# A change to a kernel

A Trainium2 kernel in raw Bass. Each change is traced through the code before it is run; then its result is given, and at the end why.

## The inputs

From the reference program:

~~~python
D_MODEL = 1024
BATCH = 1
SEQ = 512
DEPTH = 2
EPS = 1e-6
D_FF = 4 * D_MODEL
N_EVEN = (DEPTH + 1) // 2
N_ODD = DEPTH // 2
CHUNK = 128
BLOCK_Q = 128
REL_BUCKETS = 32
REL_MAX_DIST = 128
N_BIAS_HEADS = 8
SSD_D_INNER = D_MODEL
SSD_HEAD_DIM = 64
SSD_HEADS = SSD_D_INNER // SSD_HEAD_DIM
SSD_GROUPS = 4
SSD_STATE = 128
SSD_CONV = 4
SSD_CONV_CH = SSD_D_INNER + 2 * SSD_GROUPS * SSD_STATE
DIFF_HEADS = N_BIAS_HEADS
DIFF_HEAD_DIM = D_MODEL // (2 * DIFF_HEADS)
DIFF_QK = DIFF_HEADS * 2 * DIFF_HEAD_DIM
DIFF_V = DIFF_HEADS * 2 * DIFF_HEAD_DIM
EVEN_SPLITS = (SSD_D_INNER, SSD_CONV_CH, SSD_HEADS, DIFF_QK, DIFF_QK, DIFF_V)
EVEN_IN = sum(EVEN_SPLITS)
EVEN_MIX = SSD_D_INNER + DIFF_V
RET_HEADS = 4
RET_QK_DIM = 128
RET_V_DIM = 256
ROPE_BASE = 10000.0
SWA_HEADS = N_BIAS_HEADS
SWA_KV_HEADS = 2
SWA_HEAD_DIM = 64
WINDOW = 128
ODD_IN = sum(ODD_SPLITS)
ODD_MIX = RET_HEADS * RET_V_DIM + SWA_HEADS * SWA_HEAD_DIM
HEAD_DIM = 64
N_GDN = 6
N_NSA = 6
N_NSA_KV = 2
def setup_inputs(seed=0):
    out = dict(first_inputs(seed))
    for name, value in second_inputs(seed + 1).items():
        if name != "x":
            out[name + "_2"] = value
    return out
def setup_inputs(seed=0):
    import zlib
    import numpy as np
    out = dict(_drawn_inputs(seed))
    spreads = {}
    factors = {'e_conv_b': 5.192,
     'e_D': 8.0,
     'o_sinks': 8.0,
     'ln_mix_2': 6.505,
     'gdn_norm_2': 23.199,
     'nsa_pe_k_2': 8.0,
     'nsa_norm_2': 64.0,
     'sb_norm_2': 64.0,
     'ln_ffn_2': 8.0,
     'ln_ple_2': 64.0,
     'ple_norm_2': 184.601,
     'ln_final_2': 170.0,
     'nsa_pe_v_2': 8.0}
    for name, (base, spread) in spreads.items():
        noise = np.random.default_rng([zlib.crc32(name.encode()), seed]).standard_normal(out[name].shape)
        drawn = base * np.exp(spread * noise) if base else spread * noise
        out[name] = jnp.asarray(drawn.astype(out[name].dtype))
    for name, factor in factors.items():
        out[name] = (out[name] * factor).astype(out[name].dtype)
    return out
~~~

## The kernel

This version passes the check below. Parts that the changes do not touch are left out, as marked.

~~~python
from contextlib import ExitStack, contextmanager
import numpy as np
import concourse.bass as bass
from concourse import mybir
P = 128
F32 = mybir.dt.float32
F32R = mybir.dt.float32r
I32 = mybir.dt.int32
ACT = mybir.ActivationFunctionType
ALU = mybir.AluOpType
AX = mybir.AxisListType.X
D = 1024
DT = D // P
S = 512
TC = S // P
# ... lines 16 to 28 left out
def stage(nc, names):
    with ExitStack() as ctx:
        sems = [ctx.enter_context(nc.semaphore(n)) for n in names.split()]
        with nc.Block() as block:
            yield (block, *sems)
        clear_all(nc, sems)
        nc.all_engine_barrier()
# ... lines 36 to 68 left out
    def sbuf(self, name, shape):
        return self.stack.enter_context(self.k.sbuf(name, shape))
    def psum(self, name, shape):
        return self.stack.enter_context(self.k.psum(name, shape))
    def semaphores(self, lane, names):
        made = [self.stack.enter_context(self.nc.semaphore(f"{lane}_{name}")) for name in names.split()]
        self.held += made
        return made
    def lane(self, begin, length):
        self.lanes.append(Lane(begin, length))
        return self.lanes[-1]
# ... lines 80 to 86 left out
                def _(sp):
                    weave(sp, self.threads("sync"))
                @block.tensor
                def _(pe):
                    weave(pe, self.threads("tensor"))
                @block.vector
                def _(dve):
                    weave(dve, self.threads("vector"))
                @block.scalar
                def _(act):
                    weave(act, self.threads("scalar"))
                @block.gpsimd
                def _(pool):
                    weave(pool, self.threads("gpsimd"))
# ... lines 101 to 144 left out
        self.at = {}
# ... lines 146 to 148 left out
    def sbuf(self, name, shape, dtype=F32):
        return self.nc.sbuf_tensor(self.unique(name), shape, dtype)
    def psum(self, name, shape):
        return self.nc.psum_tensor(self.unique(name), shape, F32)
# ... lines 153 to 156 left out
def bias_window(rows, head, heads, at, width, n=S + P):
# ... lines 158 to 168 left out
    acc, rstd = scratch[:, 0:2 * D], scratch[:, 3 * D:3 * D + S]
    at = 2 * D
    vec_rows = scratch[:, at:at + 3 * P].rearrange("p (g n) -> p g n", g=3)
    at = 3 * D + S
    tab = scratch[0:REL_BUCKETS, at:at + HEADS + S]
    values, near = scratch[0:HEADS, at + 2 * S:at + 3 * S + P], scratch[0:HEADS, 6 * D:6 * D + BAND + P]
    at = 5 * D + S
# ... lines 176 to 197 left out
        lane = r.lane(0.0, 1.0)
# ... lines 199 to 229 left out
                nc.tensor.transpose(banks[:, 7, g * P:g * P + n], vec_rows[0:n, g, :], k.at["ident"][0:n, 0:n]).then_inc(vec_turned, 1)
# ... lines 231 to 235 left out
                    last = nc.tensor.transpose(banks[:, f % 6, c * P:(c + 1) * P], x_rows[:, c, f * P:(f + 1) * P], k.at["ident"])
# ... lines 237 to 305 left out
def modulation_lane(k, r, lane, name, a, blocks, ring, acc, time_of, taken):
    nc = k.nc
    w = modulation_rows(a)
    U, B, CHUNKS = ring.shape[1], acc.shape[1], len(blocks) * DT
# ... lines 310 to 327 left out
    def _(dve):
        for n in range(CHUNKS):
            b, c = divmod(n, DT)
            slot, total = ring[:, n % U, :], acc[:, b % B, :]
# ... lines 332 to 344 left out
        for (s, part), wait in zip(blocks, done):
# ... lines 346 to 352 left out
def shift_lane(k, r, lane, name, gain, shift, rstd, temp, split=True):
# ... lines 354 to 356 left out
    def _(act):
        for f in range(DT):
            yield 0.8 + 1.4 * f
            act.wait_ge(scaled, f + 1)
            nc.scalar.activation(k.h_hi[:, f, :].bitcast(F32R), temp[:, f, :], ACT.Identity, bias=shift(f)).then_inc(hi_done, 1)
# ... lines 362 to 382 left out
def norm_into(k, gain, shift=None, whole=None):
# ... lines 384 to 408 left out
        def _(pe):
            for f in range(DT):
                pe.wait_ge(squared, f + 1)
                last = nc.tensor.matmul(stat[:, :], k.at["ones"], hT[:, f, :], start=(f == 0), stop=(f == DT - 1))
            last.then_inc(stat_done, 1)
# ... lines 414 to 423 left out
def inverse_root(k, act, out, log, total, scale, log_done, nth=1):
    nc = k.nc
    nc.scalar.activation(log, total, ACT.Ln, bias=k.at["eps"][0:log.shape[0], :], scale=scale).then_inc(log_done, 1)
    act.wait_ge(log_done, nth)
    return nc.scalar.activation(out, log, ACT.Exp, scale=-0.5)
def copy_out(nc, engine, dst, src, scale=None):
# ... lines 430 to 438 left out
def norm_lane(k, r, lane, gain, hT, log_ms, rstd, stat, shift=None):
    nc = k.nc
    (squared, stat_done, log_done, rstd_done, scaled, hi_done, h_ready) = r.semaphores(
        "input", "squared stat_done log_done rstd_done scaled hi_done h_ready")
# ... lines 443 to 458 left out
    def _(pe):
        yield 0.1
        for f in range(DT):
            pe.wait_ge(squared, f + 1)
            last = nc.tensor.matmul(stat, k.at["ones"], hT[:, f, :], start=(f == 0), stop=(f == DT - 1))
        last.then_inc(stat_done, 1)
# ... lines 465 to 482 left out
    def __init__(self, kind, load, at, width, out, chunks=(), scale=None, tile=0, func=None, moving=None, ready=(), each=()):
        self.kind, self.load, self.at, self.width, self.out = kind, load, at, width, out
# ... lines 485 to 488 left out
def items_lane(k, r, lane, w, ranges, items, h_ready, ring, w_hi, w_lo, banks, tap=None, bias=None, quick=False):
# ... lines 490 to 495 left out
    parts = [(n, j) for n in range(len(ranges)) for j in range(n_parts[n])]
# ... lines 497 to 508 left out
        at = part % HELD * P
# ... lines 510 to 516 left out
        before = items[users[part - HELD][-1]]
# ... lines 518 to 585 left out
    def _(act):
        steps = [(split_time(part), 0, part) for part in range(len(parts))]
        for m, item in enumerate(items):
            end = item.begin + item.length
# ... lines 590 to 615 left out
    def _(dve):
        steps = [(split_time(part) + 0.1, 0, part) for part in range(len(parts))]
        for m, item in enumerate(items):
            end = item.begin + item.length
# ... lines 620 to 643 left out
def ssd_steps_lane(k, r, early, lane, a, decays, rows, tmp, dt_t, stat, dt_ready):
    nc = k.nc
    H = SSD_HEADS
    n = TC * H
    dt, dt_a, eacs, to_end, total = (decays[:, i, :] for i in range(5))
    v, mag, u, w1, corr, neg = (tmp[:, i, :] for i in range(6))
    (rows_in, turn_done, step, neg_a, d_copied, exp_done, log_done, exact_done, dt_done, sum_done, steps_ready) = r.semaphores(
        "steps", "rows_in turn_done step neg_a d_copied exp_done log_done exact_done dt_done sum_done steps_ready")
# ... lines 652 to 656 left out
    def _(sp):
        for i, name in enumerate(("e_dt_bias", "e_A_log", "e_D")):
            sp.dma_start(rows[:, i, :], a[name][0].partition_broadcast(P)).then_inc(rows_in, 16)
        yield 0.0
# ... lines 661 to 664 left out
            last = nc.tensor.transpose(stat[:, c * H:(c + 1) * H], dt_t[0:H, c * P:(c + 1) * P], k.at["ident"][0:H, 0:H])
# ... lines 666 to 717 left out
def scan_lane(k, r, lane, xbc, z, decays, scratch, banks, waits, ROUND):
    nc = k.nc
    H, G, R, N = SSD_HEADS, SSD_G, SSD_HEADS // SSD_G, SSD_HEADS * SSD_P
    dt, dt_a, eacs, to_end, total = (decays[:, i, :] for i in range(5))
    x_rows, x_dt, x_end, y, state = (scratch[:, i * N:(i + 1) * N].rearrange("p (h d) -> p h d", h=H) for i in range(5))
    at = 5 * N
# ... lines 724 to 768 left out
                last = nc.tensor.transpose(two(0)[:, f * P:(f + 1) * P], xbc[:, f, here(c)], k.at["ident"])
            last.then_inc(x_turned, 1)
            for g in range(G):
                last = nc.tensor.transpose(banks[:, 2, g * P:(g + 1) * P], xbc[:, DT + g, here(c)], k.at["ident"])
# ... lines 773 to 782 left out
                nc.tensor.matmul(banks[:, 4 + g % 2, :], k.at["after"], steps[:, g % 2, :, :], start=True, stop=True).then_inc(seg_done, 1)
# ... lines 784 to 812 left out
                last = nc.tensor.transpose(two(0)[:, f * P:(f + 1) * P], y[:, 2 * f:2 * f + 2, :].rearrange("p h d -> p (h d)"), k.at["ident"])
# ... lines 814 to 898 left out
BAND = 2 * P
# ... lines 900 to 906 left out
def diff_lane(k, r, lane, qT, kT, v_rows, v_ready, neg_lam, out_gain, mixT, banks, bias_kept, BEGIN, UNIT):
# ... lines 908 to 912 left out
    sq, rstd = r.sbuf("diff_sq", [P, S]), r.sbuf("diff_rstd", [P, S])
    logits, turned, out_ps, stat = banks[:, 0:2, :], banks[:, 2, :], banks[:, 3:5, :], banks[:, 5, :]
    (bias_in0, bias_in1, logit_done, shifted, exp_done, recip_done, lam_done, scaled, mixed, turn_done, turn_out, pv_done, sq_done,
     stat_done, log_done, rstd_done, head_done) = r.semaphores(
# ... lines 917 to 962 left out
                    last = nc.tensor.transpose(turned[:, b * P:(b + 1) * P], probs[:, n % DEEP_D, 0, b * P:(b + 1) * P], k.at["ident"])
# ... lines 964 to 1011 left out
    def _(act):
# ... lines 1013 to 1018 left out
        for time, what, n in in_time(steps):
# ... lines 1020 to 1030 left out
            elif what == "exp":
                _, _, keys, _ = unit(n)
                p = n % DEEP_D
                for m in range(2):
                    act.wait_ge(shifted, 2 * n + m + 1)
                    nc.scalar.activation(probs[:, p, m, 0:keys], probs[:, p, m, 0:keys], ACT.Exp, scale=-1.0, bias=neg_max[:, p, m:m + 1],
                                         accum_out=sums[:, p, m:m + 1]).then_inc(exp_done, 1)
# ... lines 1038 to 1047 left out
    def __init__(self, kind, source, tiles, width=COLS, rows=False, evac=None, moving=None, ready=None, pieces=1, gap=0.0, after=None, conv=None, owner=None):
        self.kind, self.source, self.tiles, self.width, self.rows = kind, source, tiles, width, rows
        self.evac, self.moving, self.ready, self.pieces, self.gap, self.after, self.conv = evac, moving, ready, pieces, gap, after, conv
# ... lines 1051 to 1070 left out
        self.rstd, self.y0 = (r.sbuf(name, [P, S])[:, :] for name in ("rstd", "y0"))
# ... lines 1072 to 1076 left out
        at = begin
        before = 0
# ... lines 1079 to 1084 left out
        self.end = at
# ... lines 1086 to 1091 left out
        before = self.holder(n, q)
# ... lines 1093 to 1095 left out
def weights_lane(ch, lane):
# ... lines 1097 to 1099 left out
    def _(sp):
        for n, b in enumerate(blocks):
# ... lines 1102 to 1109 left out
            whole = slot[:, 0:b.tiles * (D if b.kind == "down" else b.width)].rearrange("p (c n) -> p c n", c=b.tiles)
# ... lines 1111 to 1127 left out
    def _(dve):
        for n, b in enumerate(blocks):
            for q in range(b.quarters):
                yield ch.split_time(n, q) + 1.1
                dve.wait_ge(ch.hi_done, b.before + q + 1)
                keep_lo(nc, b.held(ch.w_lo, q), b.part(ch.ring[:, n % 2, :], q), b.held(ch.w_hi, q)).then_inc(ch.lo_done, 1)
def up_lane(ch, lane, name, numbers, first_set, finish_dst=None, owner=None, hooks={}):
# ... lines 1135 to 1159 left out
    def bank(b, j):
        return out[:, 4 * b.set + j, :]
# ... lines 1162 to 1164 left out
    def _(pe):
        for i, b in enumerate(blocks):
            for q in range(b.quarters):
                hi, lo = b.held(ch.w_hi, q), b.held(ch.w_lo, q)
                for j in range(b.js):
# ... lines 1170 to 1177 left out
                    if j == 0 and q == b.quarters - 1 and i in hooks:
                        for wait in blocks[i - 1].leaves:
                            pe.wait_ge(*wait)
                        for n, item in enumerate(hooks[i]):
                            for wait in item.ready:
                                pe.wait_ge(*wait)
                            for c in range(DT):
                                total = nc.tensor.matmul(out[:, 4 - 4 * b.set, n * DT + c:n * DT + c + 1], item.moving[:, c * P:(c + 1) * P],
# ... lines 1186 to 1300 left out
    def _(act):
        for i, b in enumerate(blocks):
            yield slot_time(i)
            for wait in source_ready(i) + slots(i)[2]:
                act.wait_ge(*wait)
            keep_hi(nc, slots(i)[0][:, 0:b.tiles, :], source_of(i)).then_inc(m_hi_done, 1)
    @lane.vector
    def _(dve):
        for i, b in enumerate(blocks):
            yield slot_time(i) + (1.9 if i else 1.8)
            dve.wait_ge(m_hi_done, i + 1)
            keep_lo(nc, slots(i)[1][:, 0:b.tiles, :], source_of(i), slots(i)[0][:, 0:b.tiles, :]).then_inc(m_lo_done, 1)
    return y_done
def residual_lane(ch, lane, name, last, y_done, temp, post=None, partial=None):
    k, nc, out = ch.k, ch.k.nc, ch.out
    T0, group = last.begin + last.length, last.quarter / 2
    (added, pool_added, y0_kept, squared, stat_done, log_done, rstd_done, built) = ch.r.semaphores(
        name, "added pool_added y0_kept squared stat_done log_done rstd_done built")
# ... lines 1319 to 1322 left out
        def _(dve):
            for f in range(DT):
                yield y_end(f) + 0.2
                dve.wait_ge(y_done, f + 1)
                nc.vector.tensor_tensor(k.xT[:, f, :], out[:, f, :], k.xT[:, f, :], ALU.add).then_inc(added, 1)
# ... lines 1328 to 1360 left out
    def _(pool):
        for f in on_pool:
            yield built_time(f) + 0.8
            pool.wait_ge(built, f + 1)
            nc.gpsimd.tensor_tensor(k.xT[:, f, :], k.xT[:, f, :], temp[:, f, :], ALU.add).then_inc(pool_added, 1)
# ... lines 1366 to 1378 left out
    def _(pe):
        for f in range(DT):
            yield y_end(f) + 2.0
            pe.wait_ge(squared, f + 1)
            total = nc.tensor.matmul(out[:, 0, :], k.at["ones"], temp[:, f, :], start=(f == 0), stop=(f == DT - 1))
        total.then_inc(stat_done, 1)
    return ready, [built_time(f) + (2.2 if f in on_pool else 1.9) for f in range(DT)]
def chain_norm_lane(ch, lane, name, added, times, temp, stat, gain, shift=None):
    k, nc = ch.k, ch.k.nc
    T1 = times[-1] + 2.4
    (squared, stat_done, log_done, rstd_done, scaled, hi_done, h_ready) = ch.r.semaphores(
        name, "squared stat_done log_done rstd_done scaled hi_done h_ready")
# ... lines 1391 to 1408 left out
    def _(pe):
        for f in range(DT):
            yield times[f] + 1.1
            pe.wait_ge(squared, f + 1)
            total = nc.tensor.matmul(stat, k.at["ones"], temp[:, f, :], start=(f == 0), stop=(f == DT - 1))
        total.then_inc(stat_done, 1)
        for _ in range(WARM):
# ... lines 1416 to 1434 left out
def even_mixer(k, a, tiles):
# ... lines 1436 to 1438 left out
    with k.sbuf("lam_cols", [P, 2]) as lam_cols, nc.semaphore("bias_kept") as bias_kept:
# ... lines 1440 to 1473 left out
        at, placed = BEGIN, []
# ... lines 1475 to 1486 left out
        freed, silu_done, _ = items_lane(k, r, r.lane(0.0, 1.0), w, ranges, items, h_ready, ring, w_hi, w_lo, item_banks,
                                         lambda j, i: k.vec[:, 64 + 16 * i + j:64 + 16 * i + j + 1],
                                         bias=lambda j: k.vec[:, P + 96 + j:P + 97 + j], quick=True)
        taken += [left(freed, m) for m, item in enumerate(items) if item.kind == "sums"]
        gains_lane(k, r.lane([item for item in items if item.kind == "sums"][-1].begin + 4.0, 0.0), blocks, taken)
# ... lines 1492 to 1500 left out
        def _(act):
            nc.scalar.preload_act_table_set(EXP_LN_SET)
            yield 0.0
# ... lines 1504 to 1515 left out
        items, at = values + outs, 6.0
# ... lines 1517 to 1521 left out
        freed, _, item_done = items_lane(k, r, r.lane(0.0, 1.0), sources, ranges, items, None, ring, w_hi, w_lo, item_banks, quick=True)
# ... lines 1523 to 1525 left out
        def _(act):
            act.wait_ge(item_done, v_last + 1)
            for f in range(DT):
                yield 1.3 * f
                keep_hi(nc, k.h_hi[:, f, :], ssd[:, f, :]).then_inc(ssd_hi, 1)
        @split.vector
        def _(dve):
            for f in range(DT):
                yield 0.8 + 1.3 * f
                dve.wait_ge(ssd_hi, f + 1)
                keep_lo(nc, k.h_lo[:, f, :], ssd[:, f, :], k.h_hi[:, f, :]).then_inc(ssd_lo, 1)
# ... lines 1537 to 1561 left out
    def _(pe):
        for j in range(2 * RET_H):
            yield STEP_T * j
            if j >= 2:
                pe.wait_ge(cross_done, j - 1)
            nc.tensor.matmul(banks[:, j % 2, :], k.at["swap_128"], qkT[:, j, :], start=True, stop=True).then_inc(swap_done, 1)
    @lane.gpsimd
    def _(pool):
        for j in range(2 * RET_H):
            yield STEP_T * j + 1.0
            pool.wait_ge(swap_done, j + 1)
            nc.gpsimd.tensor_tensor(qkT[:, j, :], qkT[:, j, :], cos, ALU.mult).then_inc(cos_done, 1)
# ... lines 1574 to 1588 left out
def retention_lane(k, r, lane, qkT, v_rows, gT, table, table_in, gammas, rotated, banks, BEGIN, ROUND):
# ... lines 1590 to 1596 left out
    out, sq, rstd = r.sbuf("ret_out", [P, 2, 2 * H, P]), r.sbuf("ret_sq", [P, 2 * H, P]), r.sbuf("ret_rstd", [P, H, P])
    score_ps, turned, out_ps, new_ps = (banks[:, b, :] for b in range(4))
# ... lines 1599 to 1625 left out
                    last = nc.tensor.transpose(turned[:, h * P:(h + 1) * P], qkT[:, H + h, here(c)], k.at["ident"])
# ... lines 1627 to 1732 left out
def window_lane(k, r, lane, a, sqT, k_dup, v_rows, mix, cos_done, banks, BEGIN, ROUND):
# ... lines 1734 to 1739 left out
    logits, turned, out_ps = banks[:, 0:2, 0:BAND], banks[:, 2, :].rearrange("p (u n) -> p u n", u=2), banks[:, 3, :]
# ... lines 1741 to 1750 left out
    def _(sp):
        yield -1.0
        sp.dma_start(band[:, 0:2, :], bias_window(k.window_rows, 0, 2, 0, BAND, BAND + P)).then_inc(first_in, 16)
        sp.dma_start(sinks[:, :], a["o_sinks"][0].partition_broadcast(P)).then_inc(sinks_in, 16)
        sp.dma_start(band[:, 2:HEADS, :], bias_window(k.window_rows, 2, HEADS - 2, 0, BAND, BAND + P)).then_inc(band_in, 16)
# ... lines 1756 to 1776 left out
                        last = nc.tensor.transpose(turned[:, u, b * P:(b + 1) * P], probs[:, i % 2, u, s, b * P:(b + 1) * P], k.at["ident"])
# ... lines 1778 to 1857 left out
    def _(pool):
        yield 0.0
        pool.wait_ge(sinks_in, 16)
        nc.gpsimd.tensor_scalar(neg_sinks[:, :], sinks[:, :], -1.0, None, ALU.mult).then_inc(sinks_turned, 1)
# ... lines 1862 to 1870 left out
        def _(sp):
            yield 0.0
            sp.dma_start(table[:, :], a["ret_table"][:, 2 * S:]).then_inc(table_in, 16)
# ... lines 1874 to 1913 left out
    return down_lane(ch, lane, name, [b.number for b in blocks],
                     lambda i: (*halves[i % 2], [blocks[i - 2].frees[3]] if i >= 2 else []),
                     lambda i: tiles[:, 4 * i:4 * i + 4, :], lambda i: [], lambda f: [])
def hidden_down(ch, lane, name, k, ups, downs, firsts, hidden, spare, finished, spare_free=()):
# ... lines 1918 to 1924 left out
    return down_lane(ch, lane, name, [b.number for b in downs], slot, lambda i: hidden[:, firsts[i]:firsts[i] + downs[i].tiles, :],
                     lambda i: [(finished, firsts[i] + downs[i].tiles)], bank_ready)
def even_tail(k, a, tiles, kv_dup, sv_turned, sv_rows):
    nc = k.nc
    w_in = a["o_w_in"][0]
    temp = tiles[:, DT:2 * DT, :]
    qkT, rows, gT, sqT = tiles[:, 0:DT, :], tiles[:, DT:2 * DT, :].rearrange("p f n -> p (f n)").rearrange("p (c n) -> p c n", c=TC), \
        tiles[:, 2 * DT:3 * DT, :], tiles[:, 28:32, :]
    def feat(dst, at, scale=None):
# ... lines 1934 to 1937 left out
        for at in (0, 64):
# ... lines 1939 to 1941 left out
    with Region(k) as r:
        spare = (r.sbuf("spare_hi", [P, 2, S]), r.sbuf("spare_lo", [P, 2, S]))
        outs, _ = down_blocks(a["e_w_out"][0][D:2 * D], (4, 4))
# ... lines 1945 to 1976 left out
        closing = r.lane(ch.end + 3.0, 1.0)
        sv_done, turns_in = r.semaphores("closing", "sv_done turns_in")
        @closing.sync
        def _(sp):
            sp.wait_ge(mlp_done, DT)
            sp.dma_start(tiles[:, 24:26, :], a["ret_table"][:, 0:2 * S].rearrange("p (f n) -> p f n", f=2)).then_inc(turns_in, 16)
            sp.wait_ge(turns_in, 16)
            yield 1.0
        @closing.scalar
        def _(act):
            nc.scalar.preload_act_table_set(EXP_LN_SET)
            yield 1.0
        @closing.tensor
        def _(pe):
            pe.wait_ge(*ins[-1].leaves[1])
            for c in range(TC):
                turn = nc.tensor.transpose(ch.out[:, 3, c * P:(c + 1) * P], sv_turned[:, c * P:(c + 1) * P], k.at["ident"])
            turn.then_inc(sv_done, 1)
            yield 1.0
        @closing.vector
        def _(dve):
            dve.wait_ge(sv_done, 1)
            nc.vector.tensor_copy(sv_rows, ch.out[:, 3, :].rearrange("p (c n) -> p c n", c=TC))
            yield 1.0
def odd_tail(k, a, tiles):
    with Region(k) as r:
        spare = (r.sbuf("spare_hi", [P, 2, S]), r.sbuf("spare_lo", [P, 2, S]))
        temp = tiles[:, 0:DT, :]
# ... lines 2005 to 2023 left out
V_MIX, V_GCONV, V_FFN, V_PLE, V_PLEN, V_PEK, V_PEV, V_GN, V_NN, V_SN, V_FIN, V_FCONV = 0, 8, 44, 52, 60, 68, 84, 100, 101, 102, 103, 111
# ... lines 2025 to 2051 left out
    def _(sp):
        for n, (g, at, count, col, width, src) in enumerate(rows):
            yield BEGIN + 2.0 * n
            sp.dma_start(k.vec_rows[at:at + count, g, col:col + width], src).then_inc(rows_in, 16)
    @lane.tensor
    def _(pe):
        yield BEGIN + 120.0
        pe.wait_ge(rows_in, 16 * len(rows))
# ... lines 2060 to 2064 left out
    def _(pe):
        at = 0
        for g in range(3):
            n = used[g]
            last = nc.tensor.transpose(bank[:, at:at + n], k.vec_rows[0:n, g, :], k.at["ident"][0:n, 0:n])
            at += n
        last.then_inc(vec_turned, 1)
        yield 0.0
    @lane.vector
    def _(dve):
        dve.wait_ge(vec_turned, 1)
        nc.vector.tensor_copy(k.vec2[:, 0:sum(used)], bank[:, 0:sum(used)]).then_inc(vec_out, 1)
        dve.wait_ge(vec_out, 1)
        yield 0.0
    @lane.scalar
    def _(act):
        yield 10.0
        act.wait_ge(vec_out, 1)
# ... lines 2083 to 2096 left out
    def _(sp):
        yield BEGIN - 20.0
        sp.dma_start(pos_int, a["positions_2"][0].partition_broadcast(P)).then_inc(pos_in, 16)
        yield BEGIN + 90.0
        sp.wait_ge(cos_done, 1)
        sp.wait_ge(signed, 1)
        sp.dma_start(k.turn_rows, table[:, :, :]).then_inc(kept, 16)
    @lane.tensor
    def _(pe):
        yield BEGIN + 150.0
        pe.wait_ge(kept, 16)
# ... lines 2108 to 2143 left out
    def _(act):
        yield BEGIN + 52.0
        act.wait_ge(step, 12)
        nc.scalar.activation(table[:, 1, :], ang, ACT.Sin).then_inc(sin_done, 1)
        nc.scalar.activation(table[:, 0, :], turns, ACT.Sin).then_inc(cos_done, 1)
        nc.scalar.preload_act_table_set(EXP_LN_SET)
# ... lines 2150 to 2162 left out
    def _(sp):
        yield 0.5
        for i, name, landed in ((0, "k", k_in), (1, "v", v_in)):
            rows = layer_of(a[f"nsa_cmp_{name}_w1_2"], l).rearrange("(m p) c -> p m c", p=P)
            sp.dma_start(w1[:, i, :, :], rows).then_inc(landed, 16)
        for i, name in enumerate(("k", "k", "v")):
            sp.dma_start(w2[:, i, :], layer_of(a[f"nsa_cmp_{name}_w2_2"], l)).then_inc(w2_in, 16)
# ... lines 2170 to 2210 left out
    def _(act):
        yield 22.0
        act.wait_ge(pe_out, 1)
        for i in range(2):
            nc.scalar.activation(by_group(hid[:, i, :]), by_group(hid_ps[i][:, 0:COLUMNS - 1])[:, :, 0:N_CMP], ACT.Silu,
                                 bias=pe_cols[:, i:i + 1]).then_inc(act_done, 1)
# ... lines 2217 to 2315 left out
def sparse_lane(k, r, lane, nq, ks2, kw2, vs_rows, vw_rows, cmp_out, gates, mixT, tile_out):
# ... lines 2317 to 2322 left out
    logits, turned, out_ps = r.psum("sparse_logits", [P, 2, S]), r.psum("sparse_turned", [P, 2, S]), r.psum("sparse_out", [P, S])
# ... lines 2324 to 2402 left out
    def _(act):
        def exps(n):
# ... lines 2405 to 2408 left out
            nc.scalar.activation(at, at, ACT.Exp, scale=-1.0, bias=neg_max[:, p:p + 1],
                                 accum_out=sums[:, p:p + 1]).then_inc(exp_done, 1)
# ... lines 2411 to 2422 left out
def stick_lane(k, r, lane, sq, sk, sv_rows, mixT, head_out, banks, out_ps, space, items_out, pairs_done, bank_free):
# ... lines 2424 to 2436 left out
    def _(pe):
# ... lines 2438 to 2452 left out
        for n in range(N_SB):
            at, t = head(n)
            for b in range(TC):
# ... lines 2456 to 2465 left out
                last.then_inc(sum_done, 1)
# ... lines 2467 to 2479 left out
    def _(dve):
# ... lines 2481 to 2489 left out
        for n in range(N_SB):
# ... lines 2491 to 2494 left out
            for b in range(TC):
                yield share(n + 0.1 + 0.08 * b)
                dve.wait_ge(sum_done, n * TC + b + 1)
# ... lines 2498 to 2527 left out
def head_norm_lane(k, r, lane, tiles, total_scale, banks, free_banks, space):
    nc = k.nc
    squares, log_ms, rstd = (space[:, i * 2 * S:(i + 1) * 2 * S].rearrange("p (u n) -> p u n", u=2) for i in range(3))
    gated = [j for j in range(len(tiles)) if tiles[j][2] is not None]
    (gate_done, squared, stat_done, log_done, rstd_done, normed) = r.semaphores(
# ... lines 2533 to 2536 left out
    def _(act):
        for j, (x, gain, gate, ready) in enumerate(tiles):
# ... lines 2539 to 2545 left out
            nc.scalar.activation(squares[:, j % 2, :], x, ACT.Square).then_inc(squared, 1)
# ... lines 2547 to 2550 left out
            inverse_root(k, act, rstd[:, j % 2, :], log_ms[:, j % 2, :], banks[:, j % 2, :], total_scale, log_done, j + 1).then_inc(rstd_done, 1)
    @lane.tensor
    def _(pe):
        for j in range(len(tiles)):
# ... lines 2555 to 2557 left out
            else:
                pe.wait_ge(rstd_done, j - 1)
            pe.wait_ge(squared, j + 1)
            nc.tensor.matmul(banks[:, j % 2, :], k.at["ones_64"], squares[:, j % 2, :], start=True, stop=True).then_inc(stat_done, 1)
    @lane.vector
    def _(dve):
        for j, (x, gain, _, _) in enumerate(tiles):
            yield share(j + 0.9)
            dve.wait_ge(rstd_done, j + 1)
            nc.vector.scalar_tensor_tensor(x, x, gain, rstd[:, j % 2, :], ALU.mult, ALU.mult).then_inc(normed, 1)
    @lane.gpsimd
    def _(pool):
        for j in gated:
            yield share(j + 0.95)
            pool.wait_ge(normed, j + 1)
            pool.wait_ge(gate_done, 1)
            nc.gpsimd.tensor_tensor(tiles[j][0], tiles[j][0], tiles[j][2], ALU.mult)
    return gate_done
def attention_region(k, a, l, nq, kc2, vc2, ks2, kw2, vs_rows, vw_rows, gates, sq, sk, sv_rows, gz, mixT):
    nc = k.nc
    w = layer_of(a["w_in_2"], l)
    with Region(k) as r:
        tile_out, head_out = r.semaphores("mixed", "tile_out head_out")
# ... lines 2581 to 2615 left out
        def _(act):
            nc.scalar.activation(gz[:, :, :], gz[:, :, :], ACT.Silu).then_inc(gate_done, 1)
            nc.scalar.preload_act_table_set(EXP_LN_SET)
            yield 0.0
def gdn_steps_lane(k, r, early, lane, a, l, ab, g, beta, beta_eg, to_end, gates, rows, tmp, sums, freed):
    nc = k.nc
    H = N_GDN
    n = TC * H
    rate = tmp[:, 3, 0:H]
    (rows_in, step, rate_done, exp_done, log_done, sum_done, eg_done, end_done, beta_done, steps_ready) = r.semaphores(
# ... lines 2626 to 2632 left out
    def _(sp):
        sp.dma_start(rows[:, 0, :], layer_of(a["gdn_dt_bias_2"], l).partition_broadcast(P)).then_inc(rows_in, 16)
        sp.dma_start(rows[:, 1, :], layer_of(a["gdn_a_log_2"], l).partition_broadcast(P)).then_inc(rows_in, 16)
        yield 0.0
    @lane.scalar
    def _(act):
# ... lines 2639 to 2646 left out
        act.wait_ge(sum_done, 1)
# ... lines 2648 to 2671 left out
    def _(pe):
        yield 0.5
        pe.wait_ge(step, 4)
        nc.tensor.matmul(sums[:, 0:n], k.at["upto_64"], g, start=True, stop=True)
        nc.tensor.matmul(sums[:, n:2 * n], k.at["after_64"], g, start=True, stop=True).then_inc(sum_done, 1)
    return steps_ready
def key_norm_lane(k, r, lane, tiles, silu_done, sq, rstd, stat):
    nc = k.nc
    (squared, stat_done, log_done, rstd_done, normed) = r.semaphores("qk", "squared stat_done log_done rstd_done normed")
    N = len(tiles)
    @lane.vector
    def _(dve):
        for j in range(N + 1):
            yield j / (N + 1)
            if j < N:
# ... lines 2687 to 2689 left out
                nc.vector.tensor_tensor(sq[:, j % 2, :], tiles[j][0], tiles[j][0], ALU.mult).then_inc(squared, 1)
            yield (j + 0.5) / (N + 1)
            if j:
                x, scale = tiles[j - 1]
                dve.wait_ge(rstd_done, j)
                nc.vector.scalar_tensor_tensor(x, x, scale, rstd[:, (j - 1) % 2, :], ALU.mult, ALU.mult).then_inc(normed, 1)
    @lane.tensor
    def _(pe):
        for j in range(N):
            yield (j + 0.1) / (N + 1)
            pe.wait_ge(squared, j + 1)
            if j >= 2:
                pe.wait_ge(rstd_done, j - 1)
            nc.tensor.matmul(stat[:, j % 2, :], k.at["ones_64"], sq[:, j % 2, :], start=True, stop=True).then_inc(stat_done, 1)
    @lane.scalar
    def _(act):
        nc.scalar.preload_act_table_set(EXP_LN_SET)
        for j in range(N):
# ... lines 2708 to 2711 left out
            inverse_root(k, act, rstd[:, j % 2, :], rstd[:, j % 2, :], stat[:, j % 2, :], 1.0, log_done, j + 1).then_inc(rstd_done, 1)
    return normed
def delta_lane(k, r, lane, qkv, g, beta, beta_eg, to_end, mixT, scratch, state, banks, steps_ready, normed, silu_done, ROUND):
    nc = k.nc
    H, T, LEVELS = N_GDN, GDN_T, 5
    N = H * HD
    (zeroed, prepared, turn_done, decay_done, exp_done, run_done, rows_done, run_out, masked, tb_done, qrun_done, kk_done, kq_done,
     low_done, low_t_done, attn_done, first_done, inv_done, part_done, y_done, y_out, t_done, uw_done, uw_out, new_done, new_out,
     inter_done, grow_done, state_done, intra_done, inter_out, pass_out) = r.semaphores(
# ... lines 2721 to 2731 left out
    parts = pieces(11, 5)
# ... lines 2733 to 2747 left out
    def turned(bank):
        return bank[:, 0:N].rearrange("p (t b n) -> p b t n", t=T, b=2)
# ... lines 2750 to 2753 left out
    def _(pool):
# ... lines 2755 to 2762 left out
        for c in TIMES:
# ... lines 2764 to 2771 left out
            for n in range(LEVELS):
# ... lines 2773 to 2777 left out
                nc.gpsimd.tensor_tensor(heads(parts[n]), heads(low_t), mask(f"level_{n + 1}"), ALU.mult).then_inc(part_done, 1)
# ... lines 2779 to 2787 left out
    def _(pe):
        pe.wait_ge(zeroed, 1)
        for c in TIMES:
# ... lines 2791 to 2829 left out
            for n in range(LEVELS):
                for b in range(2):
# ... lines 2832 to 2836 left out
                    for t in range(T):
                        for i in range(2):
                            at = rows_of(i)
                            last = nc.tensor.matmul((B0, B1)[b][at, t * HD:(t + 1) * HD], of_head(parts[n], b, t)[at, :],
# ... lines 2841 to 2941 left out
    def _(dve):
        for c in TIMES:
# ... lines 2944 to 2946 left out
            nc.vector.tensor_tensor(by_head(k_beta), turned(B0), col(beta_eg, c), ALU.mult).then_inc(rows_done, 1)
            nc.vector.tensor_tensor(by_head(k_end), turned(B0), col(to_end, c), ALU.mult).then_inc(rows_done, 1)
            nc.vector.tensor_tensor(by_head(v_beta), turned(B1), col(beta, c), ALU.mult).then_inc(rows_done, 1)
# ... lines 2950 to 2957 left out
            for b in range(2):
                at = slice(b * half, (b + 1) * half)
                nc.vector.tensor_tensor(low_t[:, at], low_t[:, at], (B0, B1)[b][:, 0:half], ALU.mult).then_inc(low_t_done, 1)
            dve.wait_ge(masked, c * 2 + 1)
            for b in range(2):
                at = slice(b * half, (b + 1) * half)
# ... lines 2964 to 2978 left out
            for b in range(2):
                at = slice(b * half, (b + 1) * half)
# ... lines 2981 to 3017 left out
def rotary_lane(k, r, lane, tiles, pairs_of, crossed, banks, ready, stat_free):
    nc = k.nc
    (swap_done, cross_done, cos_done, added, turn_done, turn_out) = r.semaphores(
# ... lines 3021 to 3041 left out
    def _(pool):
        for j in range(n):
            yield (j + 0.1) / steps
            pool.wait_ge(swap_done, j + 1)
            nc.gpsimd.tensor_tensor(tiles[j], tiles[j], k.cos, ALU.mult).then_inc(cos_done, 1)
# ... lines 3047 to 3058 left out
    def _(act):
        for j, (_, dst) in enumerate(pairs_of):
            yield (n + j + 1) / steps
            act.wait_ge(turn_done, j + 1)
            nc.scalar.activation(dst, banks[:, j % 2, :], ACT.Copy).then_inc(turn_out, 1)
def second_mixer(k, a, l, tiles, gain):
# ... lines 3065 to 3067 left out
    with ExitStack() as ctx:
# ... lines 3069 to 3098 left out
        with mixing as r:
# ... lines 3100 to 3105 left out
            item_banks, stat_banks, delta_banks = r.psum("item_banks", [P, 2, S]), r.psum("stat_banks", [P, 2, S]), r.psum("delta_banks", [P, 4, S])
# ... lines 3107 to 3112 left out
            const_in, = r.semaphores("tables", "const_in")
            @tables.sync
            def _(sp):
                sp.dma_start(const2[:, :], a["const2"]).then_inc(const_in, 16)
                sp.dma_start(table[:, :, :], k.turn_rows).then_inc(const_in, 16)
                yield 0.0
            @tables.tensor
            def _(pe):
                pe.wait_ge(const_in, 32)
                yield 0.0
            @tables.vector
            def _(dve):
                dve.wait_ge(const_in, 32)
                yield 0.0
            @tables.gpsimd
            def _(pool):
                pool.wait_ge(const_in, 32)
                yield 0.0
            norm = r.lane(0.0, BEGIN)
            turn_vectors_lane(k, r, r.lane(0.0, 1.0), stat_banks[:, 1, :])
            h_ready = norm_lane(k, r, norm, gain, qkv[:, 0:DT, :], kv_turned[:, 0, :], kv_turned[:, 1, :], stat_banks[:, 0, :])
            freed, silu_done, _ = items_lane(k, r, r.lane(0.0, 1.0), w, ranges, items, h_ready, ring, w_hi, w_lo, item_banks,
                                          lambda j, i: k.vec2[:, V_GCONV + 9 * i + j:V_GCONV + 9 * i + j + 1])
# ... lines 3136 to 3146 left out
def layer_tail(k, a, l, tiles):
# ... lines 3148 to 3150 left out
    with Region(k) as r:
        r.stack.enter_context(split_input(k))
        acc, pn = r.sbuf("temp", [P, DT, S]), r.sbuf("ple", [P, DT, S])
        p_hi, p_lo = r.sbuf("spare_hi", [P, K, S]), r.sbuf("spare_lo", [P, K, S])
        temp = acc[:, :, :]
        p_rows = acc[:, 0:2, :].rearrange("p f n -> p (f n)").rearrange("p (c n) -> p c n", c=TC)
        (p_in, turn_done, p_hi_done, p_ready, p_step, p_total, p_stat, p_log, p_rstd, p_normed, gate_out) = r.semaphores(
            "ple", "p_in turn_done p_hi_done p_ready p_step p_total p_stat p_log p_rstd p_normed gate_out")
        def taps(t):
            return lambda j, i: k.vec2[:, V_FCONV + 2 * FF_T * i + (2 * t + j if j < 2 else FF_T + 2 * t + j - 2):
                                       V_FCONV + 2 * FF_T * i + (2 * t + j if j < 2 else FF_T + 2 * t + j - 2) + 1]
        def sigmoid(t):
            return lambda e, j, ps: nc.scalar.activation(temp[:, 4 * t + j, :], ps, ACT.Sigmoid)
# ... lines 3164 to 3177 left out
        added, times = residual_lane(ch, r.lane(0.0, 1.0), "mix_add", outs[-1], y_done, temp)
        h_ready = chain_norm_lane(ch, r.lane(0.0, 1.0), "ffn_in", added, times, temp, ch.out[:, 0, :], lambda f: k.vec2[:, V_FFN + f:V_FFN + f + 1])
        convs[0].ready = lambda c: [(h_ready, c + 1)]
        finished, *_ = up_lane(ch, r.lane(0.0, 1.0), "ffn_up", [b.number for b in ups], 1, lambda t, j: tiles[:, 2 * t + j, :])
        ffn_done = hidden_down(ch, r.lane(0.0, 1.0), "ffn_down", k, ups, downs, firsts, tiles, (p_hi, p_lo), finished, [ples[1].frees[0]])
        ffn_added, ffn_times = residual_lane(ch, r.lane(0.0, 1.0), "ffn_add", downs[-1], ffn_done, temp)
        gate_ready = chain_norm_lane(ch, r.lane(0.0, 1.0), "gate_in", ffn_added, ffn_times, temp, ch.out[:, 0, :],
                                     lambda f: k.vec2[:, V_PLE + f:V_PLE + f + 1])
        gates[0].ready = lambda c: [(gate_ready, c + 1)]
# ... lines 3187 to 3192 stand in the diff
            sp.dma_start(p_rows, layer_of(a["p_2"], l)[0].rearrange("(c p) n -> p c n", p=P)).then_inc(p_in, 16)
        @opening.tensor
        def _(pe):
            pe.wait_ge(p_in, 16)
            for f in range(K):
                for c in range(TC):
                    turn = nc.tensor.transpose(ch.out[:, 6 + f, c * P:(c + 1) * P], p_rows[:, c, f * P:(f + 1) * P], k.at["ident"])
                turn.then_inc(turn_done, 1)
            yield 0.0
        @opening.scalar
        def _(act):
            for f in range(K):
                yield 3.0 + f
                act.wait_ge(turn_done, f + 1)
                keep_hi(nc, p_hi[:, f, :], ch.out[:, 6 + f, :]).then_inc(p_hi_done, 1)
        @opening.vector
        def _(dve):
            for f in range(K):
                yield 4.0 + f
                dve.wait_ge(p_hi_done, f + 1)
                keep_lo(nc, p_lo[:, f, :], ch.out[:, 6 + f, :], p_hi[:, f, :]).then_inc(p_ready, 1)
# ... lines 3214 to 3216 left out
        @total.gpsimd
        def _(pool):
            for f in range(DT):
# ... lines 3220 to 3227 left out
                nc.gpsimd.tensor_tensor(ch.rstd, pn[:, f, :], pn[:, f, :], ALU.mult).then_inc(p_step, 1)
                pool.wait_ge(p_step, 2 * f)
                nc.gpsimd.tensor_tensor(ch.y0, ch.y0, ch.rstd, ALU.add).then_inc(p_step, 1)
        @total.tensor
        def _(pe):
            yield stat_time - 1.0
            pe.wait_ge(p_step, 2 * DT - 1)
            pe.wait_ge(*ffn_added[1])
            nc.tensor.matmul(ch.out[:, 1, :], k.at["ones"], ch.y0, start=True, stop=True).then_inc(p_stat, 1)
        @total.scalar
        def _(act):
            yield after_norm
            act.wait_ge(p_stat, 1)
            inverse_root(k, act, ch.y0, ch.y0, ch.out[:, 1, :], 1.0 / D, p_log).then_inc(p_rstd, 1)
        @total.vector
        def _(dve):
            for f in range(DT):
                yield after_norm + 2.0 + 0.8 * f
                if f == 0:
                    dve.wait_ge(p_rstd, 1)
                nc.vector.scalar_tensor_tensor(pn[:, f, :], pn[:, f, :], k.vec2[:, V_PLEN + f:V_PLEN + f + 1], ch.y0, ALU.mult, ALU.mult
                                               ).then_inc(p_normed, 1)
        @closing.vector
        def _(dve):
            for f in range(DT):
                b = gates[f // 4]
                yield b.begin + b.length - b.quarter * (3 - f % 4) / 4 + 1.2
                dve.wait_ge(*b.leaves[f % 4])
# ... lines 3256 to 3291 stand in the diff
        k.at[name] = buf[:, at:at + array.shape[1]]
        at += array.shape[1]
def first_blocks(k, a):
    with ExitStack() as ctx:
        def sb(name, shape):
            return ctx.enter_context(k.sbuf(name, shape))
        k.vec = sb("vec", [P, 2 * P + 1])
# ... lines 3299 to 3305 left out
        with k.sbuf("sk_dup", [P, 2, S]) as sk_dup, k.sbuf("sv_rows", [P, TC, P]) as sv_rows:
            with k.sbuf("sv_turned", [P, S]) as sv_turned:
                even_tail(k, a, tiles, sk_dup, sv_turned[:, :], sv_rows[:, :, :])
            odd_mixer(k, a, tiles, sk_dup, sv_rows)
        odd_tail(k, a, tiles)
def second_blocks(k, a):
    with k.sbuf("vec2", [P, V_FCONV + 3 * 2 * FF_T]) as k.vec2, k.sbuf("tiles2", [P, FF_T, S]) as tiles:
# ... lines 3313 to 3321 stand in the diff
        def sb(name, shape):
            return ctx.enter_context(k.sbuf(name, shape))
        k.const = sb("const_sb", list(a["const"].shape))
        place(k, k.const, constants())
        k.vec_rows = sb("vec_rows", [P, 3, P])
        k.xT = sb("xT", [P, DT, S])
# ... lines 3328 to 3330 left out
INS = ["x", "c", "rel_bias", "norm_gains", "mod_w", "mod_b", "mlp_w1", "mlp_w2", "e_w_in", "e_conv_w", "e_conv_b",
# ... lines 3332 to 3335 left out
       "ln_final_2"]
def kernel(**inputs):
# ... lines 3338 to 3350 left out
    args["y"] = nc.dram_tensor("out_y", (1, S, D), F32, kind="ExternalOutput").ap()
# ... lines 3352 to 3354 left out
~~~

## The check

Each version is built for the chip and then run in the instruction-level simulator with its race detector on. The run must end, and the outputs must be finite and agree with the reference within bounds. A version can fail by a data race, a semaphore race, a deadlock, NaN or inf, wrong values, a read of memory that it has not written, or a refusal by the build. The simulator fills memory that was never written with NaN and refuses most reads of bytes that still belong to an earlier tile. The race detector takes semaphore waits and drains, with what follows from them, as order. Queue order serves between TensorE's matmuls and transposes, except in the row-tile case below; on another engine it does not order a compute instruction's write after an earlier compute instruction's read, whatever the distance. It also counts as data races, when nothing orders them, two engines on one PSUM bank and 32-partition quadrant, reads included; two matmuls from different row tiles of one tiling mode into one bank and quadrant; and two Pool instructions in which different Q7 cores both read or both write the same 16 partitions, the cores being counted from each operand's start partition. A wait on an engine's compute instruction covers its earlier compute instructions. Most reads of SBUF or PSUM bytes last written under another tensor's name are refused, padding included.

## Change 1, to the kernel above

~~~diff
--- before.py
+++ after.py
@@ -3187,6 +3187,7 @@
         gates[1].ready = lambda c: [(p_log, 1)] if c == 0 else []
         up_lane(ch, r.lane(0.0, 1.0), "gate", [b.number for b in gates], 1, owner="act")
         opening, total, closing = r.lane(0.0, 1.0), r.lane(0.0, 1.0), r.lane(0.0, 1.0)
+        x_done, = r.semaphores("closing", "x_done")
         @opening.sync
         def _(sp):
             yield -60.0
@@ -3256,36 +3257,69 @@
                 dve.wait_ge(p_normed, f + 1)
                 nc.vector.tensor_tensor(temp[:, f, :], temp[:, f, :], pn[:, f, :], ALU.mult).then_inc(gate_out, 1)
                 dve.wait_ge(gate_out, f + 1)
-                nc.vector.tensor_tensor(k.xT[:, f, :], k.xT[:, f, :], temp[:, f, :], ALU.add)
+                nc.vector.tensor_tensor(k.xT[:, f, :], k.xT[:, f, :], temp[:, f, :], ALU.add).then_inc(x_done, 1)
         @closing.scalar
         def _(act):
             yield ch.end + 5.0
             nc.scalar.preload_act_table_set(EXP_LN_SET)
         if l == 0:
             fetch_vectors_lane(k, r, r.lane(0.0, 1.0), a, 1, downs[1].begin)
-def store_output(k, a, yT):
-    nc = k.nc
-    with (
-        k.sbuf("y_rows", [P, TC, D]) as y_rows, k.psum("turned", [P, TC, 2, S]) as turned,
-        stage(nc, "turn_done out_done stored") as (block, turn_done, out_done, stored),
-    ):
-        @block.tensor
-        def _(pe):
+        else:
+            output_lane(k, ch, r.lane(ch.end, 1.0), a, tiles, (ffn_done, DT), x_done)
+def output_lane(k, ch, lane, a, tiles, hidden_used, x_done):
+    nc, r = k.nc, ch.r
+    HALF = D // 2
+    y_rows = tiles[:, 0:2 * TC, :].rearrange("p f n -> p (f n)").rearrange("p (c n) -> p c n", c=TC)
+    gain = tiles[:, 2 * TC:2 * TC + 2, :].rearrange("p f n -> p (f n)")
+    parts, total, log, rstd = r.sbuf("out_parts", [P, 2, TC]), r.sbuf("out_sum", [P, TC]), r.sbuf("out_log", [P, TC]), r.sbuf("out_rstd", [P, TC])
+    (gain_in, turn_done, squared, sum_done, log_done, rstd_done, out_done, stored) = r.semaphores(
+        "output", "gain_in turn_done squared sum_done log_done rstd_done out_done stored")
+    def bank(c, h):
+        return ch.out[:, c + 4 * (1 - h), :]
+    @lane.sync
+    def _(sp):
+        yield -40.0
+        sp.wait_ge(*hidden_used)
+        sp.dma_start(gain, a["ln_final_2"].partition_broadcast(P)).then_inc(gain_in, 16)
+        yield 20.0
+        for c in range(TC):
+            sp.wait_ge(out_done, 2 * c + 2)
+            sp.dma_start(a["y"][0, c * P:(c + 1) * P, :], y_rows[:, c, :]).then_inc(stored, 16)
+        sp.wait_ge(stored, 16 * TC)
+    @lane.tensor
+    def _(pe):
+        for h in range(2):
+            for f in range(4 * h, 4 * h + 4):
+                yield 4.0 + f if h else -2.0 + 0.2 * f
+                pe.wait_ge(x_done, f + 1)
+                for c in range(TC):
+                    last = nc.tensor.transpose(bank(c, h)[:, (f % 4) * P:(f % 4 + 1) * P], k.xT[:, f, c * P:(c + 1) * P], k.at["ident"])
+                    if f % 4 == 3:
+                        last.then_inc(turn_done, 1)
+    @lane.scalar
+    def _(act):
+        for h in range(2):
             for c in range(TC):
-                for f in range(DT):
-                    last = nc.tensor.transpose(turned[:, c, f // 4, (f % 4) * P:(f % 4 + 1) * P], yT[:, f, c * P:(c + 1) * P], k.at["ident"])
-                last.then_inc(turn_done, 1)
-        @block.vector
-        def _(dve):
-            for c in range(TC):
-                dve.wait_ge(turn_done, c + 1)
-                nc.vector.tensor_copy(y_rows[:, c, :], turned[:, c, :, :].rearrange("p b n -> p (b n)")).then_inc(out_done, 1)
-        @block.sync
-        def _(sp):
-            for c in range(TC):
-                sp.wait_ge(out_done, c + 1)
-                sp.dma_start(a["y"][0, c * P:(c + 1) * P, :], y_rows[:, c, :]).then_inc(stored, 16)
-            sp.wait_ge(stored, 16 * TC)
+                yield 12.0 + c if h else 1.0 + 0.8 * c
+                act.wait_ge(turn_done, 4 * h + c + 1)
+                if h or c:
+                    act.wait_ge(squared, 4 * h + c)
+                nc.scalar.activation(ch.rstd, bank(c, h), ACT.Square, accum_out=parts[:, h, c:c + 1]).then_inc(squared, 1)
+        yield 17.0
+        act.wait_ge(sum_done, 1)
+        inverse_root(k, act, rstd[:, :], log[:, :], total[:, :], 1.0 / D, log_done).then_inc(rstd_done, 1)
+    @lane.vector
+    def _(dve):
+        yield 16.0
+        dve.wait_ge(squared, 2 * TC)
+        nc.vector.tensor_tensor(total[:, :], parts[:, 0, :], parts[:, 1, :], ALU.add).then_inc(sum_done, 1)
+        yield 18.0
+        dve.wait_ge(gain_in, 16)
+        dve.wait_ge(rstd_done, 1)
+        for c in range(TC):
+            for h in range(2):
+                at = slice(h * HALF, (h + 1) * HALF)
+                nc.vector.scalar_tensor_tensor(y_rows[:, c, at], bank(c, h), rstd[:, c:c + 1], gain[:, at], ALU.mult, ALU.mult).then_inc(out_done, 1)
 def place(k, buf, arrays):
     at = 0
     for name, array in arrays.items():
@@ -3313,9 +3347,6 @@
         for l in range(2):
             second_mixer(k, a, l, tiles, lambda f: k.vec2[:, V_MIX + f:V_MIX + f + 1])
             layer_tail(k, a, l, tiles)
-        with k.sbuf("yT", [P, DT, S]) as yT:
-            norm_into(k, lambda f: k.vec2[:, V_FIN + f:V_FIN + f + 1], whole=yT)
-            store_output(k, a, yT)
 def build(nc, a):
     k = Kit(nc)
     with ExitStack() as ctx:
~~~

### Trace

1. Hunks in order.
- `layer_tail` gains a semaphore `x_done` from `r.semaphores("closing", "x_done")`.
- The last DVE add into `k.xT[:, f, :]` now ends in `.then_inc(x_done, 1)`, eight increments in all.
- For `l == 1` a new `output_lane` runs in the same region. It touches `tiles[:, 0:10]`, four small SBUF tensors, `ch.rstd`, all eight banks of `ch.out`, and eight semaphores.
- `store_output` goes, and in `second_blocks` the `yT`, `norm_into` and `store_output` calls go.

2. Shapes and operands. `y_rows` is tiles 0 to 7, 8*512 = 4096 = 4*1024 elements, viewed as [P, 4, 1024]. `gain` is tiles 8 and 9, 1024 elements. Each transpose writes 128 columns, `(f % 4) * P`, so four fill one 512-column fp32 bank. The final `scalar_tensor_tensor` has one PSUM tensor, `bank(c, h)`, one SBUF tensor, `gain[:, at]`, and a [P, 1] scalar from `rstd`. That is legal: the Trainium skill's PSUM page allows a VectorE instruction one tensor input from PSUM. The output is SBUF. The new tensors are a few dozen bytes per partition each, so no space sum is needed.

3. Are `tiles` free? SP does `sp.wait_ge(*hidden_used)`, which is `(ffn_done, DT)`. The down matmuls follow `m_hi_done` and `m_lo_done`, whose producers are the readers of `hidden`. The gain DMA therefore lands after those reads. DVE writes `y_rows` after `rstd_done`, far behind. Could SP's wait at -40 hold back a weight load needed by the down blocks? That depends on the times of the blocks, which are left out; nothing printed shows a cycle.

4. `turn_done` and `squared`. With h=0, f=3 increments for c=0..3, values 1..4; h=1, f=7 gives 5..8. ACT waits `4 * h + c + 1`: first 1, middle (h=1, c=0) 5, last 8. PE matmuls complete in order, so each value covers its own bank. ACT rewrites `ch.rstd` each time; `act.wait_ge(squared, 4 * h + c)` orders the rewrite: 1 for (0,1), 4 for (1,0), 7 for (1,3). The counts agree.

5. Is `ch.rstd` free of its earlier Pool use? PE waits `p_step, 2 * DT - 1` = 15 before `p_stat`, and ACT waits `p_stat` before its Ln. The new squares come later on ACT, so the Pool accesses are covered.

6. The statistics. DVE waits `squared, 2 * TC` = 8, adds the two `parts` columns and increments `sum_done`; ACT waits 1, and `inverse_root` waits `log_done` between Ln and Exp. DVE waits `rstd_done` and `gain_in` 16. The arithmetic is x * rsqrt(mean + eps) * gain on token rows, which matches the removed norm. The table set is preloaded at `ch.end + 5.0`, before the Ln at 17.

7. The output. `out_done` reaches 2 per c, and SP waits `2 * c + 2`: 2, 4, 6, 8. The final `stored` wait is 64, the sum of all four DMAs, so no partial count is relied on.

8. Banks under the transposes. `bank(c, h)` is `c + 4 * (1 - h)`: banks 4..7 for h=0 and 0..3 for h=1. Who held them? `up_lane` for the gates has first set 1, and its `bank(b, j)` is `4 * b.set + j`. `gates[1].ready` waits `p_log`, which frees bank 1, so the second gate block is the one on set 0, banks 0..3. Its results leave by `sigmoid`: `nc.scalar.activation(temp[:, 4 * t + j, :], ps, ACT.Sigmoid)`, one ACT read of bank j for each j.

9. What does `x_done` say about those reads? The closing DVE loop does `dve.wait_ge(*b.leaves[f % 4])` with `b = gates[f // 4]`, then the multiply and the add. For f=4, `x_done` = 5 implies `leaves[0]` of `gates[1]`: sigmoid j=0, bank 0. For f=5, `x_done` = 6 covers j=1; f=7, `x_done` = 8 covers j=3.

10. Now the writes. For h=1, f=4, PE does `pe.wait_ge(x_done, f + 1)`, which is 5, and then loops `for c in range(TC)`, writing banks 0, 1, 2 and 3, all at columns 0..127. Bank 0 is released. Is bank 1 released? Its reader is sigmoid j=1, which releases through `leaves[1]`, first awaited by DVE at f=5, after the increment to 5. Banks 2 and 3 stand the same way. An index of features has been used where the banks are indexed by token block.

11. Can another wait order it? Between the gate matmuls and f=4, the PE lines of the new lane wait only for `x_done` 1 to 5. The new ACT squares are never awaited by PE. DVE awaits `squared` only after all of f=0..7. A wait on sigmoid j=0 covers earlier ACT instructions, not j=1..3 after it. The yield of 8.0 past `ch.end` is only a place in the issue order, not a wait. The assignment of `leaves` is left out, but other code waits on every member of `.leaves`, and the closing loop's times fall by `b.quarter * (3 - f % 4) / 4`, so each j has its own release.

12. Is it close in time as well? The j=3 matmuls are last on PE, and their sigmoid starts after them. The f=4 transposes follow those matmuls directly on the queue once `x_done` is 5, which DVE can reach from j=0 earlier. The write to bank 3 can then meet the sigmoid's read on the same quadrants. The PSUM page says hardware does not arbitrate this, and disjoint columns do not help.

13. The first half. For h=0, f=0 waits `x_done` 1 and writes banks 4..7, while `leaves[1..3]` of `gates[0]` are awaited only for f=1..3. There, PE passes through the whole of `gates[1]`, whose weight splits may be issued after those sigmoids and so order them; the lines that place them are left out. This one stays open; step 10 does not depend on it.

14. Removed code. The deleted stages carried their own semaphores; nothing remaining waits on them.

15. Weighing. Counts, shapes and the norm close. The unclosed access is the f=4 transpose into banks 1, 2 and 3, ordered only behind the sigmoid of bank 0. The forecast is a data race between PE writes and ACT reads on a PSUM bank; the remaining doubt is whether the unseen `leaves` release all four banks at once.

Verdict before the run: it fails with a data race (chance of passing: 21 in 100).

### Result

The version failed with a data race.

~~~text
PsumBankConflict: PSUM bank conflict (core 0): PE WRITE(out_4) and the earlier Activation READ(out_4) both use PSUM bank 1, partitions 0-31, and nothing orders them: the earlier instruction is Activation instruction #1792 and engine PE is only synchronized with Activation instructions through #1791.
Prior Instruction I-29613 : ACT Activation wait:S[gate_bank_done]>=6 out=[dt.float32@temp_2_set+2560:[[4096, 128], [1, 512]]] in=[dt.float32@out_4_set+512:[[4096, 128], [1, 512]], 0, 1, 0] func=ActivationFunctionType.Sigmoid  update:S[gate_act_freed]++1
Current Instruction I-28590 :  PE Matmult out=[dt.float32@out_4_set+512:[[4096, 128], [1, 128]]] in=[dt.float32@const_sb_set:[[643, 128], [1, 128]], dt.float32@xT_set+2176:[[4096, 128], [1, 128]]] start_tensor_calc=True stop_tensor_calc=True is_transpose=True tile_size=(128, 128) tile_position=(0, 0) 
~~~

## Trying a fix

Step 10 found it: the read of `out_4_set+512` (bank 1) into `temp_2_set+2560` (f=5) is #1792, and the f=4, c=1 transpose (`xT_set+2176`) is covered only through #1791. Each half needs all four releases; step 13's first half is the same slip.

~~~diff
--- before.py
+++ after.py
@@ -3292,5 +3292,5 @@
             for f in range(4 * h, 4 * h + 4):
                 yield 4.0 + f if h else -2.0 + 0.2 * f
-                pe.wait_ge(x_done, f + 1)
+                pe.wait_ge(x_done, 4 * h + 4)
                 for c in range(TC):
                     last = nc.tensor.transpose(bank(c, h)[:, (f % 4) * P:(f % 4 + 1) * P], k.xT[:, f, c * P:(c + 1) * P], k.at["ident"])
~~~

Counts 4 and 8 come after DVE has waited for all four `leaves` of the gate block that held the half's banks, so every sigmoid read precedes the first transpose. The count also covers each `xT` slice of the half. The eight increments come from the closing loop, which needs nothing from these transposes, so a deadlock would need a left-out dependency. Remaining doubt is a later fault in the output lane that the first message hid. Chance of passing: 87 in 100.

The patched version passed the check.

The run confirms that the counts 4 and 8 give enough order; the patched version was not run on a chip. In the second half this cures the fault. That the first half "is the same slip" goes too far: the same index is used there, but the failing run reported no write before f=4, so left-out lines likely ordered it. Given up is starting a tile's transposes before its half is complete. PE waits on `gates[1].leaves` before f=4 could instead keep `f + 1`; that was not run, and it would leave the order of the first half to left-out lines.

## Why change 1 failed

The rule is the Trainium skill's PSUM page: a TensorE write beside a ScalarE read of one bank and quadrant is a collision, disjoint columns included, with an error and wrong data. Before the change the transposes stood in `store_output`, a stage after `layer_tail` and `norm_into`, with a PSUM tensor of its own; the left-out end of the region likely supplied the order. Here the columns are not even disjoint: the transpose writes 128 of the 512 columns that the sigmoid reads. A chip would be harmed when the two overlap, and also when the write lands before the read (not run).

The trace in hindsight. The forecast was right, and steps 9 and 10 decided it. Step 13 left the first half open and rested on left-out lines. Step 12's "directly" is unsupported: the first-half transposes may stand on the queue between the last gate matmuls and f=4, which does not change the missing order. The doubt in step 15 that `leaves` might release four banks at once is settled against it. The patched version's count of 4 orders the first half through the printed waits on `leaves`, so step 13's question now rests on left-out lines only for what `leaves` holds.

To carry over. When a new PE write reuses PSUM banks released one at a time, check that its waits, with the order that follows from them, cover the release of every bank the inner loop writes. A count that steps by another index than the one that selects the bank may cover only one of them.
